# A change to a kernel

A Trainium2 kernel in raw Bass. Each change is traced through the code before it is run; then its result is given, and at the end why.

## The inputs

From the reference program:

~~~python
D_MODEL = 1024
BATCH = 1
SEQ = 256
DEPTH = 2
GRID_W = 64
CTX_LEN = 256
N_MOD = 9
D_FF = 2816
EPS = 1e-6
ROPE_BASE = 10000.0
RET_WIDTH = D_MODEL // 2
RET_HEADS = 4
RET_HEAD_DIM = RET_WIDTH // RET_HEADS
RET_CHUNK = 128
S5_WIDTH = D_MODEL - RET_WIDTH
S5_GROUP = 16
S5_GROUPS = S5_WIDTH // S5_GROUP
S5_STATE = 64
S5_DT_MIN = 0.001
S5_DT_MAX = 0.1
AB_IN_WIDTH = 4 * RET_WIDTH + S5_WIDTH
NA_HEADS = 16
NA_HEAD_DIM = D_MODEL // NA_HEADS
NA_KH_MAX = 8
NA_KW = 16
NA_QBLOCK_W = 16
NA_KSPAN_W = 2 * NA_KW
NEG_INF = -1e30
kernel_name = "hybrid_retention_s5_natten_macaron_dit"
~~~

The reference program's inputs, by name, type and shape:

~~~text
x: float32 [1, 256, 1024]
c: float32 [1, 1024]
ctx: float32 [1, 256, 1024]
c_ctx: float32 [1024]
w_mod: float32 [2, 1024, 9216]
b_mod: float32 [2, 9216]
norm_g: float32 [2, 3, 1024]
ffn_w1: float32 [2, 2, 1024, 5632]
ffn_w2: float32 [2, 2, 2816, 1024]
w_in_ab: float32 [1, 1024, 2560]
w_out_ab: float32 [1, 1024, 1024]
ret_decay_logit: float32 [1, 2, 4]
s5_lam_re: float32 [1, 2, 32, 64]
s5_lam_im: float32 [1, 2, 32, 64]
s5_log_dt: float32 [1, 2, 32]
s5_b_re: float32 [1, 2, 32, 64, 16]
s5_b_im: float32 [1, 2, 32, 64, 16]
s5_c_re: float32 [1, 2, 32, 16, 64]
s5_c_im: float32 [1, 2, 32, 16, 64]
s5_d: float32 [1, 512]
s5_glu_w: float32 [1, 512, 512]
s5_glu_b: float32 [1, 512]
na_w_qkv: float32 [1, 1024, 3072]
na_w_o: float32 [1, 1024, 1024]
na_rpb: float32 [1, 16, 15, 31]
final_g: float32 [1024]
~~~

## The kernel

This version passes the check below. Parts that the changes do not touch are left out, as marked.

~~~python
from contextlib import ExitStack
import numpy as np
import concourse.bass as bass
from concourse import mybir
F32 = mybir.dt.float32
F32R = mybir.dt.float32r
ALU = mybir.AluOpType
ACT = mybir.ActivationFunctionType
AX = mybir.AxisListType
P = 128
D = 1024
KT = D // P
NCTX = 256
NLAT = 256
T = NCTX + NLAT
HALVES = ((0, 0, NCTX), (1, NCTX, T))
FF = 2816
BLOCKS = (12, 10)
N_MOD = 9
GRID_W = 64
# ... lines 21 to 35 left out
BASE, SIZE, ORDER = {}, {}, []
_n = 0
for _name, _count in SEGMENTS:
    BASE[_name], SIZE[_name] = _n, _count
# ... lines 40 to 109 left out
    for n, segment in enumerate(("na_q", "na_k", "na_v")):
        put(segment, qkv[4 * n:4 * n + 4])
    put("na_out", column_tiles(x["na_w_o"][0], 256))
# ... lines 113 to 141 left out
    at = hd * RELH * RELW + (5 - p // GRID_W + r) * RELW - 48 + p % GRID_W + c
# ... lines 143 to 145 left out
def program(nc, i, out):
    parts = nc.dram_tensor("parts", (PIECES, 2, P, 1024), F32, kind="Internal").ap()
    with ExitStack() as ctx:
        def sem(name):
            return ctx.enter_context(nc.semaphore(name))
        def sbuf(name, shape, dt=F32, scope=ctx):
            return scope.enter_context(nc.sbuf_tensor(name, shape, dt))
# ... lines 153 to 161 left out
        a_hi = sbuf("a_hi", [P, KT, T], F32R)
        a_lo = sbuf("a_lo", [P, KT, T], F32R)
        w_raw = sbuf("w_raw", [P, 2, 2048])
        w_hi = sbuf("w_hi", [P, 2, 2048], F32R)
        w_lo = sbuf("w_lo", [P, 2, 2048], F32R)
# ... lines 167 to 183 left out
        ps_all = ctx.enter_context(nc.psum_tensor("ps_all", [P, 4, 512], F32))
        ps = [ps_all[:, 2 * n:2 * n + 2] for n in range(2)]
        banks = ctx.enter_context(nc.psum_tensor("banks", [P, 4, 512], F32))
        bank = [banks[:, n] for n in range(4)]
# ... lines 188 to 197 left out
        with ExitStack() as start:
# ... lines 199 to 201 left out
        with ExitStack() as end:
            out_t = sbuf("out_t", [P, KT, NLAT], F32, end)
        with ExitStack() as even:
# ... lines 205 to 208 left out
            with ExitStack() as s5:
# ... lines 210 to 217 left out
                with ExitStack() as prep:
# ... lines 219 to 226 left out
            with ExitStack() as ret:
# ... lines 228 to 238 left out
        with ExitStack() as na:
            q_t = sbuf("q_t", [P, KT, NLAT], F32, na)
            k_t = sbuf("k_t", [P, KT, T], F32, na)
            v_tok = sbuf("v_tok", [P, 4, D], F32, na)
            prob_t = sbuf("prob_t", [P, 4, T], F32, na)
            negmax = sbuf("negmax", [P, UNITS], F32, na)
# ... lines 245 to 250 stand in the diff
        w_in = [sem("w_in0"), sem("w_in1")]
        hi_ready, lo_ready = sem("hi_ready"), sem("lo_ready")
        pe_done = sem("pe_done")
        ps_free = [sem("ps_free0"), sem("ps_free1")]
        mod_in = [sem("mod_in0"), sem("mod_in1")]
        h_in = [sem(f"h_in{n}") for n in range(KT // 2)]
# ... lines 257 to 272 left out
        s5_sem = {n: sem("s5_" + n) for n in (
            "rows", "loads", "skip", "act", "tanh", "sin", "b", "pads", "us_act", "wprod", "w", "cprod", "c", "present",
            "ang", "magic", "frac", "abs", "tables", "turned", "vt", "v", "kmm", "k", "rot", "z", "rates", "scan",
            "back", "x", "y", "gelu")}
        ret_sem = {n: sem("ret_" + n) for n in (
            "loads", "gam_in", "qk", "swapped", "rope", "gam", "exp1", "slope", "least", "cross", "exp2", "mask", "s", "p", "o",
# ... lines 279 to 285 stand in the diff
        NORM_OF = (0, 2, 3, 5)
        FFN_T0 = (0, 0, 0, NCTX)
        LAST_AT = slice(112, 112 + NLAT)
        FFN_AT = [slice(t0, T) for t0 in FFN_T0[:3]] + [LAST_AT]
        NORM_T0 = (0, 0, 0, 0, 0, NCTX, NCTX)
        AFTER_NORM = ("ffn0.up0", "s5_in", "ffn1.up0", "ffn2.up0", "na_k", "ffn3.up0")
# ... lines 292 to 302 left out
        def halves(t0):
            return [x for x in HALVES if x[1] >= t0]
# ... lines 305 to 315 left out
        def closing_to(k_norm, m, half):
            b, e = HALVES[half][1:]
            if "down" in HALVED[k_norm]:
                return ps[1][:, half, b:e]
            return ps[1][:, m, b:e] if half == 0 else banks[:, 2 + m, b:e]
        NORM_BESIDE = {"ffn0.down1": 1, "ab_out": 2, "ffn1.down1": 3, "ffn2.down1": 4, "na_out": 5, "ffn3.down1": 6}
        def norm_first(norm):
            return 0 if norm == 0 else (KT - 1 if "down" in last_h_tile(norm) else KT - 2)
        def last_h_tile(norm):
            return {1: "ffn0.down1", 2: "ab_out", 3: "ffn1.down1", 4: "ffn2.down1", 5: "na_out", 6: "ffn3.down1"}[norm]
# ... lines 326 to 337 left out
        spread_to = [bank[2], bank[0], bank[3], bank[1]]
# ... lines 339 to 342 left out
        def mod_at(segment, it, slot):
            first, per, begin, count = MOD_BESIDE.get(segment, (0, 0, 0, 0))
# ... lines 345 to 353 left out
                return 2 * it + slot + 8
            return None
        piece_raw = scaled[:].rearrange("p s t -> p (s t)")
        piece_high = normed[:].rearrange("p s t -> p (s t)").bitcast(F32R)
        piece_low = sq[:].rearrange("p s t -> p (s t)").bitcast(F32R)
        score_bank = [banks[:, 2:4, :], ps_all[:, 0:2, :]]
# ... lines 360 to 365 stand in the diff
            qd = slice(4 * b, 4 * b + 4)
            for n, (p, z) in enumerate(x):
                c = c_in[:, p, qd, :].rearrange("p c (a k) -> p c a k", a=1).broadcast_to([P, 4, 4, 16])
                l = pows[:, z, qd, :].rearrange("p c (n a) -> p c n a", a=1).broadcast_to([P, 4, 4, 16])
                ins = engine.tensor_tensor(to[n].rearrange("p (c n k) -> p c n k", c=4, n=4), c, l, ALU.mult)
            return ins
        def c_combine(engine, b, ri, of, op):
            for g in range(2):
                at = slice(64 * g, 64 * g + 64)
# ... lines 375 to 381 left out
        def mixer_loads(sp, segment):
            if segment == "ffn0.down0":
                sp.dma_start(pt[:, 0:3, :].rearrange("p a c -> p (a c)"), i["s5_rows"]).then_inc(s5_sem["rows"], 16)
                sp.dma_start(lgam, i["decay"]).then_inc(ret_sem["gam_in"], 16)
            if segment == "ret_in":
                sp.wait_ge(pe_done, BASE["s5_in"])
                sp.dma_start(lag[:], i["lags"]).then_inc(ret_sem["loads"], 16)
                sp.wait_ge(s5_sem["b"], 2)
                sp.dma_start(skip[:].rearrange("p q c -> p (q c)"), i["s5_skip"]).then_inc(s5_sem["skip"], 16)
            if segment == "ffn1.up0":
                sp.wait_ge(ret_sem["ymix"], 4)
                sp.dma_start(cond[:].rearrange("p v c -> p (v c)"), i["cond"]).then_inc(cond_in, 16)
            if segment in BIAS_BESIDE:
# ... lines 395 to 401 stand in the diff
                u = mod_at(segment, it, slot)
                if u is None:
                    return
                per, begin = MOD_BESIDE[segment][1:3]
                sp.wait_ge(mod_ready, u if per == 1 or early(it, begin + 1) else u - 1)
                src = i["w_mod"][bass.ds(u, 1)].rearrange("a p c -> (a p) c")
                sp.dma_start(mod_raw[:, slot].rearrange("p a c -> p (a c)"), src).then_inc(mod_in[slot], 16)
            def fetch_weights(n, size, slot):
                if not early(n, 2):
                    sp.wait_ge(lo_ready, n - 1)
# ... lines 412 to 423 left out
            def fetch_parts(j):
                sp.wait_ge(pe_done, BASE["ret_in"] + j - 1)
                sp.dma_start(w_hi[:, j % 2].bitcast(F32).rearrange("p (a c) -> p a c", a=2),
                             parts[2 * j - 4:2 * j - 2, 0].rearrange("a p c -> p a c")).then_inc(parts_in[j % 2], 16)
                sp.dma_start(w_lo[:, j % 2].bitcast(F32).rearrange("p (a c) -> p a c", a=2),
                             parts[2 * j - 4:2 * j - 2, 1].rearrange("a p c -> p a c")).then_inc(parts_in[j % 2], 16)
            def retention_input():
                fetch_weights(BASE["ret_in"] + 1, 2048, 1)
                sp.wait_ge(piece_stored, 32 * PIECES)
                for j in range(2, 8):
                    fetch_parts(j)
                    if j <= 3:
                        sp.wait_ge(lo_ready, BASE["ret_in"] + j - 1)
# ... lines 437 to 504 left out
        def _(act):
            passed = [0]
            def split_hi(n, size, slot, count=1):
                act.wait_ge(w_in[slot], 8 * (n + 2 - slot) - passed[0])
                if not early(n, 2):
                    act.wait_ge(pe_done, n - 1)
                nc.scalar.activation(w_hi[:, slot, 0:size], w_raw[:, slot, 0:size], ACT.Copy).then_inc(hi_ready, count)
            def piece_to_high(p):
                if p is not None:
# ... lines 514 to 518 left out
                    nc.scalar.activation(piece_high, piece_raw, ACT.Copy).then_inc(piece_hi, 1)
            def up(segment):
                t0 = FFN_T0[int(segment[3])]
                opens = segment in AFTER_NORM
                def finish(it, slot):
                    act.wait_ge(pe_done, BASE[segment] + 2 * it + slot + 1)
                    nc.scalar.activation(sil[:, slot, t0:T], ps[slot][:, 0, t0:T], ACT.Silu).then_inc(sil_ready, 1)
                    act.wait_ge(ps_free[slot], BASE[segment] // 2 + it + 1)
                    g = g_hi[:, bass.ds(2 * it + slot, 1), FFN_AT[int(segment[3])]].rearrange("p a t -> p (a t)")
                    nc.scalar.activation(g, gated[:, slot, t0:T], ACT.Copy).then_inc(g_hi_ready, 1)
# ... lines 529 to 549 left out
            def square(k_norm, k, slot):
                t0 = NORM_T0[k_norm]
# ... lines 552 to 556 left out
                act.wait_ge(ps_free[slot if per == 1 else (k // 2) % 2], n + 1)
# ... lines 558 to 596 left out
            def halved_norm(k_norm):
# ... lines 598 to 608 left out
                def root(half):
                    act.wait_ge(total_ready, PART_BASE[k_norm] + half + 1)
                    nc.scalar.activation(std[:, 2 * half:2 * half + 2], total[:, 2 * half:2 * half + 2], ACT.Sqrt,
                                         bias=eps[:, 0:1]).then_inc(std_ready, 1)
                def high(k, half):
                    b, e = HALVES[half][1:]
                    act.wait_ge(scaled_ready, made(k_norm, k, half))
                    nc.scalar.activation(a_hi[:, k, b:e], ahead[k % 4][:, b:e], ACT.Identity,
                                         bias=modv[:, col(k_norm, 0) + k, half:half + 1]).then_inc(a_hi_ready, 1)
# ... lines 618 to 633 left out
            def norm(k_norm):
# ... lines 635 to 637 left out
                t0 = NORM_T0[k_norm]
# ... lines 639 to 648 left out
                for k in range(KT):
                    act.wait_ge(scaled_ready, KT * PART_BASE[k_norm] + k + 1)
                    nc.scalar.activation(a_hi[:, k, LAST_AT], ahead[k % 4][:, NCTX:T], ACT.Identity,
                                         bias=modv[:, col(k_norm, 0) + k, 1:2]).then_inc(a_hi_ready, 1)
            def begin():
# ... lines 654 to 674 left out
                for k in range(KT):
                    act.wait_ge(scaled_ready, k + 1)
                    act.wait_ge(start_gain, k + 1)
                    for half, b, e in HALVES:
                        ins = nc.scalar.activation(a_hi[:, k, b:e], scaled[:, k % 2, b:e], ACT.Identity,
                                                   bias=modv[:, k, half:half + 1], scale=gain[:, half, k:k + 1])
                    ins.then_inc(a_hi_ready, 1)
                    nc.scalar.activation(normed[:, k % 2, NCTX:T], scaled[:, k % 2, NCTX:T], ACT.Identity,
                                         bias=modv[:, k, 1:2], scale=gain[:, 1, k:k + 1]).then_inc(normed_lat, 1)
# ... lines 684 to 687 left out
            def prepare(t):
# ... lines 689 to 700 left out
                if t == 3:
                    act.wait_ge(ret_sem["exp1"], 1)
                    nc.scalar.activation(lg[2], lg[1], ACT.Ln, bias=ones[:, 0:1]).then_inc(ret_sem["exp1"], 1)
            def mixer0():
# ... lines 705 to 707 left out
                for j in range(2):
                    if j == 0:
                        split_hi(BASE["ret_in"], 2048, 0)
                    act.wait_ge(pe_done, BASE["s5_in"] + j + 1)
# ... lines 712 to 717 left out
                def evacuate(j):
                    n = base + j
                    act.wait_ge(pe_done, n + 1)
                    p = ps[j % 2]
                    if j < 4:
                        nc.scalar.activation(qk[:, 2 * j:2 * j + 2, :], p[:, :, :], ACT.Copy).then_inc(R["qk"], 1)
                    elif j < 6:
                        nc.scalar.activation(vtok[:, :, (j - 4) * 256:(j - 3) * 256],
                                             p.rearrange("p a (b c) -> p (a b) c", b=2), ACT.Copy).then_inc(ps_free[j % 2], 1)
                    else:
                        nc.scalar.activation(gs[:, 2 * j - 12:2 * j - 10, :], p[:, :, :], ACT.Silu).then_inc(ps_free[j % 2], 1)
                def angles(b):
# ... lines 730 to 736 left out
                    nc.scalar.activation(tcos[:, b % 2], tsin[:, b % 2], ACT.Identity, bias=magic[:, 0:1]).then_inc(S["magic"], 1)
# ... lines 738 to 763 left out
                def turned(pair):
                    act.wait_ge(S["turned"], pair + 1)
                    nc.scalar.activation(vt[:, pair % 2].rearrange("p a b -> p (a b)"), bank[1 + pair % 2][:],
                                         ACT.Copy).then_inc(S["vt"], 1)
# ... lines 768 to 793 left out
                def slopes(hd):
# ... lines 795 to 797 left out
                    nc.scalar.activation(decay_of[hd][:, 0, :], lag[:], ACT.Copy, scale=lg[4][:, 4 + hd:5 + hd]).then_inc(R["slope"], 1)
# ... lines 799 to 804 left out
                def keep(hd):
                    act.wait_ge(R["o"], hd + 1)
                    nc.scalar.activation(hsq[hd], ps_sum[:], ACT.Square).then_inc(R["osq"], 1)
                    nc.scalar.activation(heads[:, hd, :], ps_sum[:], ACT.Copy).then_inc(R["kept"], 1)
                def sigmoids(j):
                    act.wait_ge(pe_done, BASE["glu"] + j + 1)
                    for m in range(2):
                        ins = nc.scalar.activation(sig[:, 2 * j + m, :], glu_to[j][m], ACT.Sigmoid,
                                                   bias=glu_b[:, 2 * j + m:2 * j + m + 1])
                    ins.then_inc(ps_free[j], 1)
# ... lines 815 to 848 left out
                split_hi(BASE["ab_out"], 2048, 0)
# ... lines 850 to 853 left out
                split_hi(BASE["ab_out"] + 1, 2048, 1)
# ... lines 855 to 857 left out
                nc.scalar.activation(hstd[:], bank[1][:, 0:16], ACT.Sqrt, bias=eps[:, 0:1], scale=D / P).then_inc(R["std"], 1)
                for hd in range(4):
                    act.wait_ge(R["mixed"], hd + 1)
                    nc.scalar.activation(a_hi[:, 4 + hd, :], heads[:, hd, :], ACT.Copy).then_inc(R["cast"], 1)
                down("ab_out")
            def mixer1():
                N = na_sem
                def exps(j):
                    _, _, at = pair_of(j)
                    act.wait_ge(N["max"], j + 1)
                    if j >= 2:
                        act.wait_ge(N["turned"], 2 * j - 2)
                    for n in range(2):
                        u = 2 * j + n
# ... lines 872 to 884 stand in the diff
                            if segment == "na_q":
                                ins = nc.scalar.activation(
                                    q_t[:, 2 * j + m, :].rearrange("p (r c) -> p r c", c=GRID_W),
                                    p[:, m, NCTX:T].rearrange("p (r c) -> p r c", c=GRID_W)[:, :, ::-1],
# ... lines 889 to 898 stand in the diff
                        act.wait_ge(N["o"], 2 * j - 2)
                    act.wait_ge(N["turned"], 2 * j + 2)
                    nc.scalar.activation(prob_t[:, at:at + 2, :], ps[1][:, :, :], ACT.Copy).then_inc(N["copied"], 1)
# ... lines 902 to 913 stand in the diff
                high(PAIRS // 2 - 1)
                down("na_out")
            begin()
            for f in range(4):
                if f == 1:
# ... lines 919 to 928 left out
        def _(dve):
# ... lines 930 to 934 left out
            def split_lo(n, size, slot, count=1):
                dve.wait_ge(hi_ready, n + 1)
                nc.vector.tensor_tensor(w_lo[:, slot, 0:size], w_raw[:, slot, 0:size],
                                        w_hi[:, slot, 0:size].bitcast(F32), ALU.subtract).then_inc(lo_ready, count)
            def piece_to_low(p):
                if p is not None:
# ... lines 941 to 959 left out
            def mod_beside(segment, it, slot, between):
                u = mod_at(segment, it, slot)
                if u is None:
# ... lines 963 to 967 left out
            def up(segment):
                t0 = FFN_T0[int(segment[3])]
                opens = segment in AFTER_NORM
                def gating(it, slot):
                    dve.wait_ge(sil_ready, g_base(segment) + 2 * it + slot + 1)
                    nc.vector.tensor_tensor(gated[:, slot, t0:T], sil[:, slot, t0:T], ps[slot][:, 1, t0:T],
                                            ALU.mult).then_inc(ps_free[slot], 1)
                def low(j, slot):
                    dve.wait_ge(g_hi_ready, g_base(segment) + j + 1)
                    hi, lo = [x[:, bass.ds(j, 1), FFN_AT[int(segment[3])]].rearrange("p a t -> p (a t)") for x in (g_hi, g_lo)]
                    nc.vector.tensor_tensor(lo, gated[:, slot, t0:T], hi.bitcast(F32), ALU.subtract).then_inc(g_split, 1)
# ... lines 979 to 1003 left out
            def residual(n, slot, at, pair, t0, gated_by=gate):
                dve.wait_ge(pe_done, n + 1)
# ... lines 1006 to 1011 left out
                ins.then_inc(ps_free[slot], 1)
# ... lines 1013 to 1043 left out
            def halved_norm(k_norm):
                n = BASE[AFTER_NORM[k_norm]]
                g = (k_norm // 3) * 24 + (k_norm % 3) * KT
                def residual_half(half):
# ... lines 1048 to 1052 left out
                    ins.then_inc(h_half if half == 0 else ps_free[1], 1)
# ... lines 1054 to 1063 left out
                def scale(k, half):
# ... lines 1065 to 1067 left out
                    nc.vector.scalar_tensor_tensor(ahead[k % 4][:, b:e], h[:, k, b:e], gain[:, half, k:k + 1],
                                                   bank[half][:, b:e], ALU.mult, ALU.mult).then_inc(scaled_ready, 1)
                def low(k, half):
                    b, e = HALVES[half][1:]
                    dve.wait_ge(a_hi_ready, made(k_norm, k, half))
                    nc.vector.scalar_tensor_tensor(a_lo[:, k, b:e], ahead[k % 4][:, b:e],
                                                   modv[:, col(k_norm, 0) + k, half:half + 1],
                                                   a_hi[:, k, b:e].bitcast(F32), ALU.add, ALU.subtract).then_inc(a_ready, 1)
# ... lines 1076 to 1109 left out
            def norm(k_norm):
# ... lines 1111 to 1113 left out
                t0 = NORM_T0[k_norm]
# ... lines 1115 to 1182 left out
            def root_mean(k_norm):
                t0 = NORM_T0[k_norm]
# ... lines 1185 to 1302 left out
            def mixer0():
# ... lines 1304 to 1380 left out
                def rope(j):
                    for m in range(2):
# ... lines 1383 to 1387 left out
                        nc.vector.tensor_tensor(x, x, p, add).then_inc(R["rope"] if m == 0 else ps_free[j % 2], 1)
# ... lines 1389 to 1430 left out
                def gated_head(hd):
                    dve.wait_ge(R["kept"], hd + 1)
                    nc.vector.tensor_tensor(heads[:, hd, :], heads[:, hd, :], gs[:, hd, :], mul).then_inc(R["gated"], 1)
                def y_mix(j):
                    dve.wait_ge(ps_free[j], (BASE["glu"] + j) // 2 + 1)
                    for m in (2 * j, 2 * j + 1):
                        link(nc.vector.tensor_tensor(y[:, m, :], y[:, m, :], sig[:, m, :], mul))
                        link(nc.vector.tensor_copy(a_hi[:, m, :], y[:, m, :]))
                        nc.vector.tensor_tensor(a_lo[:, m, :], y[:, m, :], a_hi[:, m, :].bitcast(F32), sub).then_inc(R["ymix"], 1)
# ... lines 1440 to 1442 left out
                dve.wait_ge(pe_done, BASE["glu"])
# ... lines 1444 to 1446 left out
                for m in range(4):
                    ins = nc.vector.tensor_tensor(a_lo[:, 4 + m, :], y[:, m, :], a_hi[:, 4 + m, :].bitcast(F32), sub)
                ins.then_inc(R["y_split"], 1)
                split_lo(BASE["glu"] + 1, width("glu"), 1)
# ... lines 1451 to 1455 left out
                split_lo(BASE["ab_out"], 2048, 0)
# ... lines 1457 to 1462 left out
                split_lo(BASE["ab_out"] + 1, 2048, 1)
# ... lines 1464 to 1466 left out
                dve.wait_ge(pe_done, BASE["glu"] + 2)
                dve.wait_ge(R["gated"], 4)
                for hd in range(5):
                    if hd < 4:
                        dve.wait_ge(R["spread"], hd + 1)
                        nc.vector.tensor_tensor(heads[:, hd, :], heads[:, hd, :], spread_to[hd][:], mul).then_inc(R["mixed"], 1)
                    if hd:
                        dve.wait_ge(R["cast"], hd)
                        nc.vector.tensor_tensor(a_lo[:, 3 + hd, :], heads[:, hd - 1, :], a_hi[:, 3 + hd, :].bitcast(F32),
                                                sub).then_inc(R["mix"], 1)
                pair_down("ab_out", 1, 0)
            def pair_down(segment, k_norm, t0):
# ... lines 1479 to 1483 left out
                for j in range(SIZE[segment]):
                    if segment == "ab_out" and j == 0:
                        pass
                    elif j < SIZE[segment] - 1:
                        split_lo(BASE[segment] + j + 1, 2048, 1 - j % 2)
                    else:
                        split_lo(BASE[nxt], width(nxt), 0)
                    if j < SIZE[segment] - 1 or not closing(segment):
                        residual(BASE[segment] + j, j % 2, 2 * j, 2, t0)
            def mixer1():
                N = na_sem
# ... lines 1495 to 1511 stand in the diff
                    dve.wait_ge(N["added"], j + 1)
                    nc.vector.tensor_reduce(negmax[:, 2 * j:2 * j + 2], score_bank[j % 2], AX.X, ALU.max,
                                            negate=True).then_inc(N["max"], 1)
                def scale_probs(j):
                    _, _, at = pair_of(j)
                    dve.wait_ge(N["exp"], 2 * j + 2)
                    nc.vector.reciprocal(recip[:, 2 * j:2 * j + 2], rowsum[:, 2 * j:2 * j + 2]).then_inc(N["recip"], 1)
                    dve.wait_ge(N["recip"], j + 1)
                    for n in range(2):
                        nc.vector.tensor_scalar(prob[at + n], prob[at + n], recip[:, 2 * j + n:2 * j + n + 1], None,
                                                ALU.mult).then_inc(N["scaled"], 1)
# ... lines 1523 to 1533 stand in the diff
                for j in range(PAIRS):
                    if j + 2 < PAIRS:
# ... lines 1536 to 1541 stand in the diff
                pair_down("na_out", 4, NCTX)
            nc.vector.memset(ones[:], 1.0).then_inc(set_done, 1)
            nc.vector.memset(mean_c[:], 1.0 / D).then_inc(set_done, 1)
            nc.vector.memset(eps[:], EPS).then_inc(set_done, 1)
            begin()
            for f in range(4):
# ... lines 1548 to 1558 left out
            for k in range(KT):
                nc.vector.scalar_tensor_tensor(out_t[:, k, :], h[:, k, NCTX:T], gains[:, 48 + k:49 + k],
                                               ps_sum[:, NCTX:T], ALU.mult, ALU.mult).then_inc(final_ready, 1)
        @block.gpsimd
        def _(pool):
            def add_squares(k_norm):
                t0 = NORM_T0[k_norm]
                pool.wait_ge(sq_summed, KT * k_norm)
                for k in range(1, KT - 2):
# ... lines 1568 to 1570 left out
                    nc.gpsimd.tensor_tensor(sq_acc[:, t0:T], sq[:, 0, t0:T] if k == 1 else sq_acc[:, t0:T],
                                            sq[:, k % 2, t0:T], ALU.add).then_inc(sq_summed, 2 if k == 1 else 1)
            def mixer0():
# ... lines 1574 to 1578 left out
                pool.wait_ge(pe_done, BASE["s5_in"])
# ... lines 1580 to 1595 left out
        def _(pe):
            def turn(dst, src, n=P):
                return pe.transpose(dst, src, const[0:n, C_IDENT:C_IDENT + n])
            def three(dst, w, x, start, stop_, before_lo=None):
                pe.matmul(dst, w[1], x[0], start=start, stop=False)
                pe.matmul(dst, w[0], x[0], start=False, stop=False)
                if before_lo:
                    before_lo()
                return pe.matmul(dst, w[0], x[1], start=False, stop=stop_)
            def up(segment):
                t0 = FFN_T0[int(segment[3])]
                def body(it):
                    for slot in range(2):
                        pe.wait_ge(lo_ready, BASE[segment] + 2 * it + slot + 1)
                        pe.wait_ge(ps_free[slot], BASE[segment] // 2 + it)
# ... lines 1611 to 1616 left out
                        mm.then_inc(pe_done, 1)
# ... lines 1618 to 1624 left out
            def down(segment):
                f, b = int(segment[3]), int(segment[-1])
                t0, K = FFN_T0[f], BLOCKS[b]
                g_end = g_base(segment) + K
                def tile(it, slot):
                    pe.wait_ge(lo_ready, BASE[segment] + 2 * it + slot + 1)
                    pe.wait_ge(ps_free[slot], BASE[segment] // 2 + it)
# ... lines 1632 to 1638 left out
                    mm.then_inc(pe_done, 1)
# ... lines 1640 to 1648 left out
            def close(k_norm, K, pair, weights, rows):
# ... lines 1650 to 1657 left out
                pe.wait_ge(lo_ready, n + 1)
                pe.wait_ge(ps_free[1], n // 2)
                part(range(K), 0).then_inc(half_done, 1)
# ... lines 1661 to 1680 left out
                part(range(6, K), 1).then_inc(pe_done, 1)
# ... lines 1682 to 1692 left out
            def halved_opening(k_norm):
                n = BASE[AFTER_NORM[k_norm]]
                def unit(slot, k, b, e, half):
# ... lines 1696 to 1702 left out
                    if k == KT - 1:
                        mm.then_inc(pe_done, 1)
                pe.wait_ge(lo_ready, n + 1)
                pe.wait_ge(ps_free[0], n // 2)
# ... lines 1707 to 1725 left out
            def norm(k_norm):
                t0 = NORM_T0[k_norm]
# ... lines 1728 to 1800 left out
            def opening(k_norm):
                segment, t0 = AFTER_NORM[k_norm], NCTX
# ... lines 1803 to 1819 left out
            def mixer0():
# ... lines 1821 to 1922 left out
                def head_out(hd):
                    pe.wait_ge(R["p"], hd + 1)
                    if hd:
                        pe.wait_ge(R["kept"], hd)
# ... lines 1927 to 1937 left out
                def head_spread(hd):
                    pe.wait_ge(R["rstd"], 1)
                    if hd == 2:
                        pe.wait_ge(R["kept"], 4)
# ... lines 1942 to 1946 left out
                def glu_tile(j):
                    n = BASE["glu"] + j
                    pe.wait_ge(lo_ready, n + 1)
# ... lines 1950 to 1954 left out
                    mm.then_inc(pe_done, 1)
                def out_tile(j, ks):
                    n = BASE["ab_out"] + j
                    pe.wait_ge(lo_ready, n + 1)
                    pe.wait_ge(ps_free[j], n // 2)
                    w = [x[:, j].rearrange("p (k m f) -> p k m f", k=KT, m=2) for x in (w_hi, w_lo)]
                    for k in ks:
                        if k < 4:
                            pe.wait_ge(R["mix"], k + 1)
# ... lines 1964 to 1968 left out
                    if k == 3:
                        mm.then_inc(pe_done, 1)
                for b in range(8):
# ... lines 1972 to 1982 left out
                    else:
                        for n in (6, 7):
                            pe.wait_ge(ps_free[n % 2], (BASE["ret_in"] + n) // 2 + 1)
# ... lines 1986 to 2007 left out
                pe.wait_ge(ps_free[1], (BASE["glu"] + 1) // 2 + 1)
# ... lines 2009 to 2018 left out
                w = [x[:, 1].rearrange("p (k m f) -> p k m f", k=KT, m=2) for x in (w_hi, w_lo)]
                close(2, KT, 2, lambda k, m: [x[:, k, m] for x in w],
                      lambda k, b, e: (a_hi[:, (k + 4) % 8, b:e], a_lo[:, (k + 4) % 8, b:e]))
            def pair_tile_from(segment, j):
                n, slot = BASE[segment] + j, j % 2
                pe.wait_ge(lo_ready, n + 1)
                pe.wait_ge(ps_free[slot], n // 2)
                w = [x[:, slot].rearrange("p (k m f) -> p k m f", k=KT, m=2) for x in (w_hi, w_lo)]
                for k in range(KT):
                    for m in range(2):
# ... lines 2029 to 2065 stand in the diff
                        pe.wait_ge(N["exp"], 2 * j - 2)
                    for n in range(2):
                        rows = slice(64 * n, 64 * n + 64)
                        pe.matmul(score_bank[j % 2][:, n], q_t[rows, tile, s * P:(s + 1) * P], k_t[rows, tile, :],
                                  start=True, stop=True).then_inc(N["s"], 1)
                def turn_probs(j):
                    _, _, at = pair_of(j)
                    if j:
                        pe.wait_ge(N["copied"], j)
                    for n in range(2):
                        pe.wait_ge(N["scaled"], 2 * j + n + 1)
                        for t in range(4):
                            mm = turn(ps[1][:, n, t * P:(t + 1) * P], prob[at + n][:, t * P:(t + 1) * P])
                        mm.then_inc(N["turned"], 1)
# ... lines 2080 to 2111 stand in the diff
                    mixer0()
                if f == 3:
                    mixer1()
                if f == 3:
                    norm(5)
                    spread(5)
# ... lines 2118 to 2125 left out
def kernel(**inputs):
# ... lines 2127 to 2133 left out
    out = nc.dram_tensor("out", (KT, P, NLAT), F32, kind="ExternalOutput").ap()
    program(nc, aps, out)
    got = run_bass_kernel_spmd(nc, [arrays], core_ids=[0]).results[0]["out"]
    return np.ascontiguousarray(got.reshape(D, NLAT).T).reshape(1, NLAT, D)
~~~

## The check

Each version is built for the chip and then run in the instruction-level simulator with its race detector on. The run must end, and the outputs must be finite and agree with the reference within bounds. A version can fail by a data race, a semaphore race, a deadlock, NaN or inf, wrong values, a read of memory that it has not written, or a refusal by the build. The simulator fills memory that was never written with NaN and refuses most reads of bytes that still belong to an earlier tile.

## Change 1, to the kernel above

~~~diff
--- before.py
+++ after.py
@@ -245,6 +245,9 @@
             rowsum = sbuf("rowsum", [P, UNITS], F32, na)
             recip = sbuf("recip", [P, UNITS], F32, na)
             bias = sbuf("bias", [P, NH, 6, GRID_W], F32, na)
+        with ExitStack() as mixed:
+            mix_hi = sbuf("mix_hi", [P, KT, NLAT], F32R, mixed)
+            mix_lo = sbuf("mix_lo", [P, KT, T], F32R, mixed)
         const_in, ident_in, columns_in, cond_in = sem("const_in"), sem("ident_in"), sem("columns_in"), sem("cond_in")
         set_done = sem("set_done")
         cond_ready = sem("cond_ready")
@@ -279,7 +282,7 @@
             "osq", "kept", "gated", "sum", "std", "rstd", "spread", "mixed", "cast", "mix", "y_split", "ymix")}
         na_sem = {n: sem("na_" + n) for n in (
             "bias", "masked", "s", "added", "max", "exp", "recip", "scaled", "turned", "copied", "o",
-            "hi", "mix")}
+            "hi", "mix", "values", "kept", "bias_rest")}
         out_stored = sem("out_stored")
         piece_in, piece_hi, piece_lo, piece_stored = sem("piece_in"), sem("piece_hi"), sem("piece_lo"), sem("piece_stored")
         parts_in = [sem("parts_in0"), sem("parts_in1")]
@@ -360,6 +363,13 @@
         PAIRS = UNITS // 2
         def pair_of(j):
             return j // 2, j % 2, 2 * (j % 2)
+        def attention_out(tile, b, e):
+            at = NLAT * (tile % 2)
+            return bank[0][:, at + b:at + e]
+        def value_block(j):
+            return j + 3 if 1 <= j <= 12 else None
+        def value_split(j):
+            return {1: 2, 5: 3, 9: 4}.get(j)
         def q_(name):
             return pt[:, STATE.index(name), :]
         def c_products(engine, b, to, x):
@@ -395,7 +405,7 @@
                 sp.wait_ge(pe_done, BASE["na_k"])
                 n = 8 * BIAS_BESIDE.index(segment)
                 sp.dma_start(bias[:, n:n + 8].rearrange("p h r c -> p (h r c)"), i["na_bias"][:, n * 384:(n + 8) * 384]
-                             ).then_inc(na_sem["bias"], 16)
+                             ).then_inc(na_sem["bias_rest" if n else "bias"], 16)
         @block.sync
         def _(sp):
             def fetch_mod(segment, it, slot):
@@ -872,13 +882,11 @@
                         nc.scalar.activation(prob[at + n], score_bank[j % 2][:, n], ACT.Exp, bias=negmax[:, u:u + 1],
                                              accum_out=rowsum[:, u:u + 1]).then_inc(N["exp"], 1)
                 norm(4)
-                for segment in ("na_k", "na_q", "na_v"):
+                for segment in ("na_k", "na_q"):
                     for j in range(4):
                         n = BASE[segment] + j
                         if n > BASE["na_k"]:
                             split_hi(n + 1, 2048, 1 - j % 2)
-                        if segment == "na_v" and j == 3:
-                            exps(0)
                         act.wait_ge(pe_done, n + 1)
                         p = ps[j % 2]
                         for m in range(2):
@@ -889,10 +897,16 @@
                                     ACT.Copy, scale=0.125)
                             elif segment == "na_k":
                                 ins = nc.scalar.activation(k_t[:, 2 * j + m, :], p[:, m, :], ACT.Copy)
-                        if segment == "na_v":
-                            ins = nc.scalar.activation(v_tok[:, :, j * 256:(j + 1) * 256],
-                                                       p[:].rearrange("p a (b c) -> p (a b) c", b=2), ACT.Copy)
                         ins.then_inc(ps_free[j % 2], 1)
+                def keep_values(i):
+                    j, half = i // 2, i % 2
+                    if half == 0:
+                        act.wait_ge(N["values"], j + 1)
+                    else:
+                        act.wait_ge(pe_done, BASE["na_v"] + j + 1)
+                    nc.scalar.activation(v_tok[:, 2 * half:2 * half + 2, j * 256:(j + 1) * 256],
+                                         bank[1].rearrange("p (b c) -> p b c", b=2), ACT.Copy
+                                         ).then_inc(ps_free[j % 2] if half else N["kept"], 1)
                 def copy_turned(j):
                     _, _, at = pair_of(j)
                     if j >= 2:
@@ -902,12 +916,21 @@
                 def high(tile):
                     act.wait_ge(N["o"], 4 * tile + 4)
                     nc.scalar.activation(
-                        a_hi[:, tile, LAST_AT].rearrange("p (r c) -> p r c", c=GRID_W),
-                        bank[tile % 2][:, 0:NLAT].rearrange("p (r c) -> p r c", c=GRID_W)[:, :, ::-1],
+                        mix_hi[:, tile, :].rearrange("p (r c) -> p r c", c=GRID_W),
+                        attention_out(tile, 0, NLAT).rearrange("p (r c) -> p r c", c=GRID_W)[:, :, ::-1],
                         ACT.Copy).then_inc(N["hi"], 1)
+                split_hi(BASE["na_v"] + 1, 2048, 1)
+                keep_values(0)
+                exps(0)
                 for j in range(PAIRS):
                     if j + 1 < PAIRS:
                         exps(j + 1)
+                    if value_split(j):
+                        split_hi(BASE["na_v"] + value_split(j), 2048, value_split(j) % 2)
+                    if j == 0:
+                        keep_values(1)
+                    if value_block(j - 1) is not None and value_block(j - 1) % 2:
+                        keep_values(value_block(j - 1) // 2)
                     copy_turned(j)
                     if j >= 2 and j % 2 == 0:
                         high(j // 2 - 1)
@@ -1495,17 +1518,18 @@
                 norm(4)
                 b = bias[:].rearrange("p h r c -> p (h r) c")
                 window = const[:, C_WINDOW:C_WINDOW + GRID_W].rearrange("p (a c) -> p a c", a=1).broadcast_to([P, 24, GRID_W])
-                for x in range(12):
-                    if x:
-                        split_lo(BASE["na_k"] + x + 1, 2048, (x + 1) % 2)
-                    if x >= 8:
-                        if x == 8:
-                            dve.wait_ge(N["bias"], 32)
-                        at = slice(24 * x - 192, 24 * x - 168)
-                        nc.vector.tensor_tensor(b[:, at], b[:, at], window, ALU.min).then_inc(N["masked"], 1)
+                def masked(x):
+                    dve.wait_ge(N["bias" if x < 2 else "bias_rest"], 16)
+                    at = slice(24 * x, 24 * x + 24)
+                    nc.vector.tensor_tensor(b[:, at], b[:, at], window, ALU.min).then_inc(N["masked"], 1)
+                for x in range(1, 9):
+                    split_lo(BASE["na_k"] + x + 1, 2048, (x + 1) % 2)
+                    if x >= 6 and x < 8:
+                        masked(x - 6)
                 def maxima(j):
                     tile, s, at = pair_of(j)
                     dve.wait_ge(N["s"], 2 * j + 2)
+                    dve.wait_ge(N["masked"], tile // 2 + 1)
                     local = score_bank[j % 2][:, :, NCTX:T]
                     nc.vector.tensor_tensor(local, local, bias[:, 2 * tile:2 * tile + 2, 2 - 2 * s:6 - 2 * s, :].rearrange("p h r c -> p h (r c)"),
                                             ALU.add).then_inc(N["added"], 1)
@@ -1523,11 +1547,10 @@
                 def low(tile):
                     dve.wait_ge(N["hi"], tile + 1)
                     nc.vector.tensor_tensor(
-                        a_lo[:, tile, LAST_AT].rearrange("p (r c) -> p r c", c=GRID_W),
-                        bank[tile % 2][:, 0:NLAT].rearrange("p (r c) -> p r c", c=GRID_W)[:, :, ::-1],
-                        a_hi[:, tile, LAST_AT].bitcast(F32).rearrange("p (r c) -> p r c", c=GRID_W),
+                        mix_lo[:, tile, 0:NLAT].rearrange("p (r c) -> p r c", c=GRID_W),
+                        attention_out(tile, 0, NLAT).rearrange("p (r c) -> p r c", c=GRID_W)[:, :, ::-1],
+                        mix_hi[:, tile, :].bitcast(F32).rearrange("p (r c) -> p r c", c=GRID_W),
                         ALU.subtract).then_inc(N["mix"], 1)
-                dve.wait_ge(N["masked"], 4)
                 maxima(0)
                 maxima(1)
                 scale_probs(0)
@@ -1536,6 +1559,10 @@
                         maxima(j + 2)
                     if j + 1 < PAIRS:
                         scale_probs(j + 1)
+                    if value_split(j):
+                        split_lo(BASE["na_v"] + value_split(j), 2048, value_split(j) % 2)
+                    if j in (2, 3):
+                        masked(j)
                     if j >= 2 and j % 2 == 0:
                         low(j // 2 - 1)
                 low(PAIRS // 2 - 1)
@@ -2029,37 +2056,53 @@
                         mm = three(ps[slot][:, m, :], [x[:, k, m] for x in w], (a_hi[:, (k + 4) % 8, :], a_lo[:, (k + 4) % 8, :]),
                                    k == 0, k == KT - 1)
                 mm.then_inc(pe_done, 1)
-            def pair_tile(segment, j, K, at, before=None, t0=0, rows=None):
+            def pair_tile(segment, j, t0=0):
                 n, slot = BASE[segment] + j, j % 2
                 pe.wait_ge(lo_ready, n + 1)
                 pe.wait_ge(ps_free[slot], n // 2)
-                w = [x[:, slot, 0:K * 256].rearrange("p (k m f) -> p k m f", k=K, m=2) for x in (w_hi, w_lo)]
-                for k in range(K):
-                    if before:
-                        before(k)
+                w = [x[:, slot].rearrange("p (k m f) -> p k m f", k=KT, m=2) for x in (w_hi, w_lo)]
+                for k in range(KT):
                     for m in range(2):
-                        mm = three(ps[slot][:, m, t0:T], [x[:, k, m] for x in w],
-                                   (a_hi[:, at + k, rows or slice(t0, T)], a_lo[:, at + k, rows or slice(t0, T)]),
-                                   k == 0, k == K - 1)
+                        mm = three(ps[slot][:, m, t0:T], [x[:, k, m] for x in w], (a_hi[:, k, t0:T], a_lo[:, k, t0:T]),
+                                   k == 0, k == KT - 1)
                 mm.then_inc(pe_done, 1)
-            def value_tile(segment, j):
-                n, slot = BASE[segment] + j, j % 2
+            def attended_tile(j):
+                n, slot = BASE["na_out"] + j, j % 2
                 pe.wait_ge(lo_ready, n + 1)
                 pe.wait_ge(ps_free[slot], n // 2)
-                w = [x[:, slot].rearrange("p (k f) -> p k f", k=KT) for x in (w_hi, w_lo)]
-                for t in range(4):
-                    o = ps[slot][:, t // 2, (t % 2) * 256:(t % 2) * 256 + 256]
-                    for k in range(KT):
-                        mm = three(o, [x[:, k, t * P:(t + 1) * P] for x in (a_hi, a_lo)], [x[:, k] for x in w],
+                w = [x[:, slot].rearrange("p (k m f) -> p k m f", k=KT, m=2) for x in (w_hi, w_lo)]
+                for k in range(KT):
+                    if j == 0:
+                        pe.wait_ge(na_sem["mix"], k + 1)
+                    for m in range(2):
+                        mm = three(ps[slot][:, m, NCTX:T], [x[:, k, m] for x in w], (mix_hi[:, k, :], mix_lo[:, k, 0:NLAT]),
                                    k == 0, k == KT - 1)
                 mm.then_inc(pe_done, 1)
+            def value_part(i):
+                j, t = i // 4, i % 4
+                n, slot = BASE["na_v"] + j, j % 2
+                if t == 0:
+                    pe.wait_ge(lo_ready, n + 1)
+                if t == 0 and j:
+                    pe.wait_ge(ps_free[1 - slot], (n - 1) // 2 + 1)
+                if t == 2:
+                    pe.wait_ge(na_sem["kept"], j + 1)
+                w = [x[:, slot].rearrange("p (k f) -> p k f", k=KT) for x in (w_hi, w_lo)]
+                o = bank[1][:, (t % 2) * 256:(t % 2) * 256 + 256]
+                for k in range(KT):
+                    mm = three(o, [x[:, k, t * P:(t + 1) * P] for x in (a_hi, a_lo)], [x[:, k] for x in w],
+                               k == 0, k == KT - 1)
+                if t == 1:
+                    mm.then_inc(na_sem["values"], 1)
+                if t == 3:
+                    mm.then_inc(pe_done, 1)
             def mixer1():
                 N = na_sem
                 halved_opening(4)
                 for j in range(2, 4):
-                    pair_tile("na_k", j, 8, 0)
+                    pair_tile("na_k", j)
                 for j in range(4):
-                    pair_tile("na_q", j, 8, 0, None, NCTX)
+                    pair_tile("na_q", j, NCTX)
                 def scores_of(j):
                     tile, s, at = pair_of(j)
                     if j >= 2:
@@ -2080,32 +2123,36 @@
                 def outputs_of(j):
                     tile, s, at = pair_of(j)
                     pe.wait_ge(N["copied"], j + 1)
+                    pe.wait_ge(ps_free[(tile // 2) % 2], (BASE["na_v"] + tile // 2) // 2 + 1)
                     if s == 0 and tile >= 2:
                         pe.wait_ge(N["mix"], tile - 1)
                     for t in range(4):
                         for n in range(2):
                             head = 2 * tile + n
-                            mm = pe.matmul(bank[tile % 2][64 * n:64 * n + 64, s * P:(s + 1) * P],
+                            mm = pe.matmul(attention_out(tile, s * P, (s + 1) * P)[64 * n:64 * n + 64],
                                            v_tok[:, t, 64 * head:64 * head + 64], prob_t[:, at + n, t * P:(t + 1) * P],
                                            start=(t == 0), stop=(t == 3))
                     mm.then_inc(N["o"], 2)
-                for j in range(3):
-                    value_tile("na_v", j)
+                value_part(0)
+                for slot in range(2):
+                    pe.wait_ge(ps_free[slot], BASE["na_v"] // 2)
                 scores_of(0)
-                value_tile("na_v", 3)
-                pe.wait_ge(ps_free[0], BASE["na_out"] // 2)
+                value_part(1)
                 scores_of(1)
+                value_part(2)
                 scores_of(2)
-                pe.wait_ge(ps_free[1], BASE["na_out"] // 2)
+                value_part(3)
                 for j in range(PAIRS):
                     turn_probs(j)
                     if j:
                         outputs_of(j - 1)
                     if j + 3 < PAIRS:
                         scores_of(j + 3)
+                    if value_block(j) is not None:
+                        value_part(value_block(j))
                 outputs_of(PAIRS - 1)
                 for j in range(4):
-                    pair_tile("na_out", j, 8, 0, lambda k: pe.wait_ge(N["mix"], k + 1) if j == 0 else None, NCTX, LAST_AT)
+                    attended_tile(j)
             begin()
             for f in range(4):
                 if f == 1:
~~~

### Trace

1. Hunks in order.
- SBUF: `mix_hi` [P,8,256] and `mix_lo` [P,8,512], F32R, in a new scope opened after `na` closes.
- Semaphores `values`, `kept`, `bias_rest`.
- `attention_out` places every tile in `bank[0]`, at column 256*(tile%2); `value_block` and `value_split` are schedules.
- Bias loads split over two semaphores.
- ACT: na_v leaves the segment loop; `keep_values` drains `bank[1]` into `v_tok`; `high` writes `mix_hi`.
- DVE: masking moved; splits of na_v+2, na_v+3, na_out moved into the pair loop; `low` writes `mix_lo`.
- PE: `value_part` (16 parts) in `bank[1]`; `attended_tile` reads mix; `outputs_of` targets `bank[0]`.

2. Does the new scope trample live data? It opens where `na` opened, as `even` and `end` do. `q_t` is 8*256*4 = 8 KiB per partition and `k_t` is 16 KiB. So `mix_hi[:, tile]` lies on `q_t[:, tile]`, and `mix_lo[:, tile, 0:256]` on the first half of `k_t[:, tile]`. The readers of these are `scores_of(2*tile)` and `scores_of(2*tile+1)` on PE. `high(tile)` waits `N["o"] >= 4*tile+4`, incremented by `outputs_of(2*tile+1)`, issued on PE after those scores; the Trainium skill's TensorE page states that matmuls complete in program order. `low` follows through `N["hi"]`. The overlay is ordered, and no space beyond `na` is needed. `attended_tile(0)` waits `mix >= k+1` for each k, so both buffers are written before they are read.

3. Bias. `masked(0)` and `masked(1)` cover rows 0..47 of (h r), heads 0 to 7, and wait `bias >= 16`; `masked(2)` and `masked(3)` cover heads 8 to 15 and wait `bias_rest >= 16`. The loads go to those semaphores by `n`. `maxima(j)` waits `masked >= tile//2+1`: tile 4 needs 3. `masked(2)` is issued at j=2, `maxima(8)` at j=6. The order holds. The SP position of the two loads is in left-out lines.

4. Splits. DVE x=1..8 splits na_k+2..na_k+9, which is na_v+1. The pair loop adds na_v+2 at j=1, na_v+3 at j=5, na_v+4 (na_out) at j=9. ACT does the same order: the na_q loop ends with na_v+0, then na_v+1, then 2, 3, 4. `split_hi(na_v+2)` needs `pe_done >= na_v+1`, given by `value_part(3)` before the PE loop. `split_hi(na_out)` at j=9 needs tile 2, part 11, at PE j=8. The counts agree.

5. Can the value parts deadlock? First trips: `value_part(0)`, scores 0, `value_part(1)` raises `values` to 1; ACT `keep_values(0)` raises `kept` to 1; then `exps(0)`. Part 2 needs `kept >= 1`. `scores_of(2)` needs `exp >= 2`. Part 3 raises `pe_done`, and ACT at j=0 does `keep_values(1)`, raising `ps_free[0]`.
Middle: PE j=1..4 do parts 4..7. ACT j=3 does `keep_values(2)` after part 5; PE j=3 part 6 needs `kept >= 2`. ACT j=5 does `keep_values(3)` before `copy_turned(5)`; `outputs_of(4)` at PE j=5 (tile 2) needs that `ps_free[1]` count and `mix >= 1` from DVE j=2.
Last: part 15 at PE j=12, `keep_values(7)` at ACT j=13, `outputs_of(12)` at PE j=13. No cycle appears.

6. Is `bank[1]` safe for the early `value_part(0)`? It waits `lo_ready` for na_v, which the in-order DVE raises long after norm 4's `bank[half]` reads. Within a tile, part 2 waits `kept`; part 4 waits `ps_free` for the previous half. PE writes and ACT reads alternate. This bank is clean. The explicit `ps_free` waits before `scores_of(0)` also cover ps[0] and ps[1].

7. `v_tok`: `keep_values(i)` writes blocks 2*half..2*half+1, columns 256*j. `outputs_of` reads heads 2*tile and 2*tile+1, in column block tile//2, after `ps_free[(tile//2)%2] >= (na_v + tile//2)//2+1`, which only the half-1 copy reaches; half 0 precedes it on ACT. Closed.

8. `bank[0]` now serves both parities. The old code used `bank[tile % 2]`. Is PE's write of tile t+1 ordered against the reads of tile t? The readers are `high(t)` on ACT and `low(t)` on DVE. The only related PE wait is `if s == 0 and tile >= 2: pe.wait_ge(N["mix"], tile - 1)`. For t=0: `outputs_of(2)` writes tile 1, so s=0 and tile=1: no mix wait at all. Its waits are `copied >= 3` and `ps_free[0]` for na_v+0, met long before. `copied` reaches 3 from `copy_turned(2)` on ACT at j=2, and `high(0)` is the very next ACT instruction. PE goes through `turn_probs(3)` and then `outputs_of(2)`, into `bank[0][:, 256:384]`, while ACT reads `bank[0][:, 0:256]` and DVE `low(0)` reads it after `hi`.

9. Does `turn_probs(3)` close it? It waits `copied >= 3` and `scaled >= 7, 8`. `scale_probs(3)` is in DVE's j=2 trip before `low(0)`; `exps(3)` is in ACT's j=2 trip before `high(0)`. `scores_of(5)` waits `exp >= 8`, also earlier. None follows `high(0)` or `low(0)`.
Middle, t=2: `outputs_of(6)` writes tile 3 and waits `mix >= 2`, so tiles 0 and 1 only; `low(2)` is not covered. Last, t=6: `outputs_of(14)` waits `mix >= 6`, that is tiles 0..5, while `high(6)` and `low(6)` need not have finished.

10. Does it matter, since the columns differ? The PSUM page of the Trainium skill says that TensorE writing and ScalarE or VectorE reading one bank in the same quadrant collide even on disjoint columns, and that synchronisation must be by bank and quadrant. The output spans all 128 partitions over n=0,1, and both readers span all of them. The quadrants coincide. Written bits are not the trouble: each `start` finds the other half's group already finished.

11. Remaining: `low` has one PSUM input, so it is legal; `attended_tile` uses `ps[slot]` after its `ps_free` count; `copied` waits cover ps[1].

12. Forecast: values, counts and deadlock checks close, while `bank[0]` has PE writes of one tile unordered with ACT and DVE reads of the previous one on seven tile boundaries. A PSUM bank conflict is expected to be reported first; a detector that compared only bytes would let it through.

Verdict before the run: it fails with a data race (chance of passing: 24 in 100).

### Result

The version failed with a data race.

~~~text
PsumBankConflict: PSUM bank conflict (core 0): PE WRITE(banks) and the earlier Activation READ(banks) both use PSUM bank 4, partitions 0-31, and nothing orders them: the earlier instruction is Activation instruction #804 and engine PE is only synchronized with Activation instructions through #803.
Prior Instruction I-2716 : ACT Activation wait:S[na_o]>=4 out=[dt.float32r@mix_hi_set:[[2048, 128], [1, 256]]] in=[dt.float32@banks_set+63:[[2048, 128], [64, 4], [-1, 64]], 0, 1, 0] func=ActivationFunctionType.Copy  update:S[na_hi]++1
Current Instruction I-11210 :  PE Matmult wait:S[ps_free0]>=70 out=[dt.float32@banks_set+256:[[2048, 64], [1, 128]]] in=[dt.float32@prob_t_set:[[2048, 128], [1, 128]], dt.float32@v_tok_set+128:[[4096, 128], [1, 64]]] start_tensor_calc=True stop_tensor_calc=False tile_size=(128, 64) tile_position=(0, 0) 
~~~

## Trying a fix

Step 8 already found this. I-2716, with `na_o`>=4 and `mix_hi`, is `high(0)`; I-11210, writing `banks_set+256` from `v_tok_set+128`, is head 2 in `outputs_of(2)`. One shared `bank[0]` needs the preceding tile's `mix` count, so the two-tile allowance must become one.

~~~diff
--- before.py
+++ after.py
@@ -2125,6 +2125,6 @@
                     pe.wait_ge(N["copied"], j + 1)
                     pe.wait_ge(ps_free[(tile // 2) % 2], (BASE["na_v"] + tile // 2) // 2 + 1)
-                    if s == 0 and tile >= 2:
-                        pe.wait_ge(N["mix"], tile - 1)
+                    if s == 0 and tile:
+                        pe.wait_ge(N["mix"], tile)
                     for t in range(4):
                         for n in range(2):
~~~

`mix >= tile` means `low(tile - 1)` has finished, and `low` follows `high` through `hi`, so both readers precede the next write. The risk is a deadlock: `low(0)` needs `outputs_of(1)`, `scores_of(4)`, `exps(3)` and `copy_turned(2)`, all reachable before `outputs_of(2)`, and later tiles repeat that. A hidden fault in left-out loads or the overlaid buffers remains possible, but the printed counts close. Chance of passing: 86 in 100.

The patched version passed the check.

The pass confirms that waiting for `low(tile - 1)` closes the reported conflict, and that no second fault lay behind it in the simulator; the patched version was not run on a chip. The patch cures the fault and keeps every line of the change; the two lines that it replaces were there before it. It gives up the overlap in which PE fills one tile while ACT and DVE still read the one before.

## Why change 1 failed

The rule, in the Trainium skill's PSUM page, goes by bank and quadrant, not by columns. Before the change, `bank[tile % 2]` protected these lines: the next tile went to the other bank, so a wait for the tile two back covered every reuse. If the accesses overlap on a chip, that page says a collision error and mostly wrong read data follow; not run.

The trace in hindsight. The trace's forecast was right: step 8 found the exact pair that the message reports, and step 10 supplied the bank rule that makes disjoint columns no defence.

Step 12 is false in part: "unordered with ACT and DVE reads of the previous one on seven tile boundaries". DVE's `low` is unordered on all seven. ACT's `high` is unordered on four, from tiles 0, 2, 4 and 6. For tiles 1, 3 and 5 the next tile's `ps_free` wait needs `keep_values(3)`, `(5)` or `(7)`, in ACT trips 5, 9 and 13, after `high` in trips 4, 8 and 12. So step 8's "The only related PE wait" holds for `low`, but not for `high` of those three tiles.

Step 6 rested partly on norm lines left out, and step 3 on SP's load positions, as it said. The patched version keeps the value schedule and passed, so the deadlock question of step 5 is settled for the simulator.

To carry over. When outputs that alternated between two PSUM banks are moved into one, recheck every reuse wait by bank and quadrant: a wait for the tile two back no longer covers the previous tile's readers, even when its columns differ.
